# A change to a kernel

A Trainium2 kernel in raw Bass. Each change is traced through the code before it is run; then its result is given, and at the end why.

## The inputs

From the reference program:

~~~python
D_MODEL = 1024
BATCH = 1
SEQ = 512
DEPTH = 1
N_MEM = 256
CONV_CH = D_MODEL
CONV_WIDTH = 31
N_HEADS = 8
HEAD_DIM = D_MODEL // N_HEADS
ATTN_W = N_HEADS * HEAD_DIM
IDX_HEADS = 8
IDX_DIM = 64
TOPK_MAX = 256
Q_BLOCK = 128
X_HEADS = 4
X_HEAD_DIM = 128
X_W = X_HEADS * X_HEAD_DIM
D_FF = 4 * D_MODEL
EPS = 1e-6
IN_SIZES = (CONV_CH, CONV_CH, ATTN_W, ATTN_W, ATTN_W, IDX_HEADS * IDX_DIM, IDX_DIM, IDX_HEADS, D_MODEL, D_MODEL)
IN_WIDTH = sum(IN_SIZES)
ML_HEADS = 4
ML_QK = 64
ML_V = 128
ML_CONV = 4
ML_CHUNK = 64
MLA_HEADS = 8
MLA_NOPE = 64
MLA_ROPE = 32
MLA_V = 64
MLA_Q_RANK = 256
MLA_KV_RANK = 128
ROPE_THETA = 10000.0
D_FF_2 = 4 * D_MODEL
ML_WIDTH = ML_HEADS * ML_V
MLA_WIDTH = MLA_HEADS * MLA_V
MIX_WIDTH = ML_WIDTH + MLA_WIDTH
QK_COLS = 2 * ML_HEADS * ML_QK
GATE_COLS = 2 * ML_HEADS
IN_WIDTH_2 = QK_COLS + 2 * ML_WIDTH + GATE_COLS + MLA_Q_RANK + MLA_KV_RANK + MLA_ROPE
_drawn_inputs = setup_inputs
def setup_inputs(seed=0):
    out = dict(first_inputs(seed))
    for name, value in second_inputs(seed + 1).items():
        if name != "x":
            out[name + "_2"] = value
    return out
def setup_inputs(seed=0):
    import zlib
    import numpy as np
    out = dict(_drawn_inputs(seed))
    spreads = {}
    factors = {'norm_mix_g': 3.359,
     'b_gate': 8.0,
     'conv_ln_g': 5.128,
     'conv_ln_b': 5.342,
     'norm_x_g': 8.0,
     'norm_mem_g': 8.0,
     'conv_b_2': 15.195,
     'q_norm_2': 7.379,
     'kv_norm_2': 2.695,
     'norm_ffn_g': 4.187,
     'ml_head_norm_2': 7.511}
    for name, (base, spread) in spreads.items():
        noise = np.random.default_rng([zlib.crc32(name.encode()), seed]).standard_normal(out[name].shape)
        drawn = base * np.exp(spread * noise) if base else spread * noise
        out[name] = jnp.asarray(drawn.astype(out[name].dtype))
    for name, factor in factors.items():
        out[name] = (out[name] * factor).astype(out[name].dtype)
    return out
~~~

## The kernel

This version passes the check below. Parts that the changes do not touch are left out, as marked.

~~~python
from contextlib import ExitStack
import numpy as np
import concourse.bass as bass
from concourse import mybir
ALU = mybir.AluOpType
ACT = mybir.ActivationFunctionType
AX = mybir.AxisListType
F32 = mybir.dt.float32
F32R = mybir.dt.float32r
I32 = mybir.dt.int32
P = 128
D = 1024
# ... lines 13 to 33 left out
HALVES = 6
UPS = 4 * HALVES
BY_ORDER = ("L11", "S1", "S3", "S2", "L22", "L12", "S4")
SLOT = {name: n for n, name in enumerate(BY_ORDER)}
LEFT = ("L11", "L21", "L22", "L12")
SLOT["L21"] = SLOT["S1"]
M1, M5, M7, M6, M4, M2, M3 = range(7)
# ... lines 41 to 44 left out
def done_before(s, g):
    return (PARTS_DONE * HALVES + KB) * s + PARTS_DONE * g
def evac_before(s, g):
    return (PARTS_DONE * HALVES + WHOLE_STEPS + 1 + 2 * KB) * s + PARTS_DONE * g
def added_at(s, i):
    return evac_before(s, HALVES) + WHOLE_STEPS + 1 + (2 - s) * (i + 1)
def evens_first(s, g):
    return s == 1 and g < 2
def b_before(s, g):
    return (10 * HALVES + KB) * s + 10 * g
# ... lines 55 to 59 left out
def sum_at(s, j, n):
    g, p = j // 4, j // 2 % 2
    if evens_first(s, g):
        return 8 * (HALVES * s + g) + (p + n if n == 1 else 1 + 3 * p + n)
    return 8 * (HALVES * s + g) + 4 * p + n
# ... lines 65 to 135 left out
squares_added ssq_added ssqg_added start_hi start_ready start_scaled stat_ready stat_root tap_done
topk_step uq_out vm_rows wi_copied wi_turned x2_done x2_gained apart_hi apart_lo dn_sum dn_done dn_evac b_sum b_cast b_ready y_pool y_scaled y_written half_done half_rooted half_sums part_sq part_ssq qk_tanh post_tree post_sq first_w first_x
# ... lines 138 to 158 left out
def program(nc, stream, xT, memT, cols_in, consts_in, pos_in, out):
    with ExitStack() as ctx:
# ... lines 161 to 236 left out
        dn_raw = at("dn_raw", [P, 7, 1024], G0)
# ... lines 238 to 307 left out
        x_landed = [sem(f"x{i}_and_{name}_landed") for i, name in enumerate(LEFT)]
        dn_landed, LANDED_X, APART = x_landed, 16, 1
        x_again = sem("x_landed_again")
        out_landed = sem("out_landed")
        sems = {n: sem(n) for n in SEMAPHORES.split()}
        block = ctx.enter_context(nc.Block())
        def w_slot(t, slot, k, n=P):
            return t[:, slot, k * n:(k + 1) * n]
# ... lines 316 to 351 left out
        def _(sp):
# ... lines 353 to 366 left out
            def left(s, g, which):
                q = HALVES * s + g
                for name, last in zip(LEFT, (M1, M5, M4, M2)):
                    if name not in which:
                        continue
                    if g > 0:
                        sp.wait_ge(sems["dn_done"], done_before(s, g - 1) + 2 * (last + 1))
                    elif s == 0:
# ... lines 375 to 377 left out
                    sp.dma_start(dn_raw[:, SLOT[name], :], stream[CHUNKS + 4 * q + LEFT.index(name)]
                                 ).then_inc(dn_landed[LEFT.index(name)], 16)
# ... lines 380 to 387 left out
            left(0, 0, ("L11", "L21"))
            ring(CH["FF1"])
            left(0, 0, ("L22", "L12"))
            for c in range(CH["FF1"] + 1, CH["FF1"] + 4):
                ring(c)
            for g in range(HALVES):
                if g > 0:
                    left(0, g, LEFT)
                for j in range(4):
                    ring(CH["FF1"] + 4 * (g + 1) + j)
            for c in range(CH["FF1"] + UPS + 4, CH["FF2"] + 4):
                ring(c)
            left(1, 0, LEFT)
            for c in range(CH["FF2"] + 4, CH["FF2"] + 10):
                ring(c)
            left(1, 1, LEFT)
            for c in range(CH["FF2"] + 10, CH["FF2"] + 12):
                ring(c)
            for g in range(2, HALVES):
                left(1, g, LEFT)
                for j in range(4):
                    ring(CH["FF2"] + 4 * (g + 1) + j)
            for c in range(CH["FF2"] + UPS + 4, CHUNKS):
                ring(c)
            vector_adds = [j for j in range(KB) if j not in POOL_ADDS]
            for h in range(2):
                t = slice(h * HT, h * HT + HT)
                for i in range(KB):
                    if i in POOL_ADDS:
                        sp.wait_ge(sems["y_pool"], h * len(POOL_ADDS) + POOL_ADDS.index(i) + 1)
                    else:
                        sp.wait_ge(sems["y_written"], h * len(vector_adds) + vector_adds.index(i) + 1)
                    sp.dma_start(out[:, i, t], y_out[:, i, t]).then_inc(out_landed, 16)
            sp.wait_ge(out_landed, 16 * 2 * KB)
        @block.gpsimd
        def _(pool):
            nc.gpsimd.memset(conv_in[:, :, 0:PAD], 0.0).then_inc(sems["pad_zeroed"], 1)
            def remainder(c, j):
# ... lines 426 to 434 stand in the diff
                        pool.wait_ge(sems["dn_sum"], 4 * q + 3)
                    elif name == "L22":
                        pool.wait_ge(sems["dn_sum"], 4 * q + 2)
                    elif name in ("S2", "L12"):
                        pool.wait_ge(sems["dn_sum"], 4 * q + 4)
                    nc.gpsimd.tensor_tensor(dn_rest[:, n, :], dn_raw[:, n, :], dn_top[n].bitcast(F32), ALU.subtract
                                            ).then_inc(sems["apart_lo"], 1)
            last = CH["FF2"] // RING
            mix = CH["WO"] // RING
            spare = slice(NOPE + ROPE, P)
            def first_remainder(half, done):
                t = slice(half * T, half * T + T)
                nc.gpsimd.tensor_tensor(w_lo[:, 0, t], w_raw[:, 0, t], w_hi[:, 0, t].bitcast(F32), ALU.subtract
                                        ).then_inc(done, 1)
            pool.wait_ge(sems["apart_hi"], 1)
            first_remainder(0, sems["apart_lo"])
            pool.wait_ge(w_hi_done, 1)
            first_remainder(1, w_lo_done)
            pool.wait_ge(w_lo_done, RING)
            with pool.Fori(1, CH["FF1"] // RING) as i:
                for j in range(RING):
                    remainder(RING * i + j, j)
            for c in range(CH["FF1"] // RING * RING, CH["FF1"] + 4):
                remainder(c, c % RING)
            for g in range(HALVES):
                rest(0, g)
                for c in range(CH["FF1"] + 4 * (g + 1), CH["FF1"] + 4 * (g + 2)):
                    remainder(c, c % RING)
            for c in range(CH["FF1"] + UPS + 4, CH["CQ"] // RING * RING):
                remainder(c, c % RING)
            pool.wait_ge(sems["pv_done"], 4 * MLA_G)
            pool.wait_ge(w_lo_done, CH["CQ"] // RING * RING)
            nc.gpsimd.memset(qh[spare, :, :], 0.0).then_inc(sems["qk_rows_zeroed"], 1)
            pool.wait_ge(sems["qk_rows_zeroed"], 1)
# ... lines 469 to 488 left out
            def ml_lo(h):
# ... lines 490 to 492 left out
                nc.gpsimd.tensor_tensor(mix_lo[h], hml[:, h % 2, :], mix_hi[h].bitcast(F32), ALU.subtract
# ... lines 494 to 526 left out
            rest(1, 0, ("L11",))
# ... lines 528 to 532 left out
            for g in range(2, HALVES):
# ... lines 534 to 545 left out
        def _(pe):
# ... lines 547 to 552 left out
            def bank_free(o, first=None):
                if (o if first is None else first) >= DVE_FROM + RING:
                    pe.wait_ge(evac_dve, o - RING + 1 - DVE_FROM)
                elif first is not None or RING <= o <= DVE_FROM:
                    pe.wait_ge(evac_act, o - RING + 1)
            def chunk(c, slot, o, bank, hi, lo, width=T, ready=None, base=0, first=None, ks=range(KB)):
# ... lines 559 to 562 left out
                for k in ks:
                    if ready is not None:
                        pe.wait_ge(ready, base + k + 1)
                    m = three(ps[bank][:, 0:width], w_slot(w_hi, slot, k), w_slot(w_lo, slot, k),
# ... lines 567 to 569 left out
            def stage(name, n, hi, lo, width=T, ready=None, base=0):
                c0, o0 = CH[name], O[name]
                if n <= RING:
                    for j in range(n):
                        chunk(c0 + j, (c0 + j) % RING, o0 + j, (o0 + j) % RING, hi, lo, width,
                              ready if j == 0 else None, base)
                    return
                with pe.Fori(0, n // RING) as i:
                    for j in range(RING):
                        chunk(RING * i + c0 + j, (c0 + j) % RING, RING * i + (o0 + j), (o0 + j) % RING,
                              hi, lo, width, ready if j == 0 else None, base, first=o0 + j)
            def token_major(c0, o0, blocks, hi, lo, ready=None, base=0, beside=None, first=0):
                for t in range(first, RING):
                    slot = (c0 + t) % RING
                    for b in range(blocks):
# ... lines 585 to 590 left out
                        for kk in range(2):
                            k = 2 * t + kk
                            if ready is not None and b == 0:
                                pe.wait_ge(ready, base + k + 1)
                            o = ps[(o0 + b) % RING][:, :]
                            xh, xl = hi[:, k, b * P:(b + 1) * P], lo[:, k, b * P:(b + 1) * P]
                            wh, wl = w_slot(w_hi, slot, kk, T), w_slot(w_lo, slot, kk, T)
# ... lines 598 to 678 left out
                    pe.wait_ge(w_lo_done if kk else sems["apart_lo"], 1)
# ... lines 680 to 688 left out
            token_major(CH["V"], O["V"], TB, xu_hi, xu_lo, sems["start_ready"], 0, x_scales(0, (3, 2)), first=1)
            token_major(CH["V"] + 4, O["V"] + 4, TB, xu_hi, xu_lo, beside=x_scales(1, (0, 0)))
            stage("KI", 1, a_hi, a_lo, T, sems["start_ready"], KB)
            for j in range(4):
# ... lines 693 to 699 left out
                elif j == 2:
# ... lines 701 to 703 left out
            def mem_sums():
                pe.wait_ge(sems["mem_added"], 3)
                pe.wait_ge(sems["stat_root"], 1)
# ... lines 707 to 715 left out
            def mem_values(t, b):
# ... lines 717 to 730 left out
                elif b == MB - 1:
                    m.then_inc(chunk_done, 1)
            for n in range(3 * IDX_HEADS):
# ... lines 734 to 745 left out
                elif n % 3 < MB:
# ... lines 747 to 787 left out
            def x_hook(n):
                if n in X_FILLED:
                    quarter = 2 * 4 + X_FILLED.index(n)
# ... lines 791 to 794 left out
            def x_score(G, qb, o):
                h = G - X_G
                pe.wait_ge(evac_dve, O["QX"] + h + 1 - DVE_FROM)
                if h == 0 and qb < 2:
                    pe.wait_ge(sems["stat_root"], 3)
                return mm(o, qxT[:, h, qb * P:(qb + 1) * P], kxT[:, h, :])
            attend(X_G, XH, x_score, lambda G, kb: vx[:, kb, (G - X_G) * P:(G - X_G + 1) * P], x_hook)
            for j in range(XH):
                c = CH["OX"] + j
                pe.wait_ge(w_lo_done, c + 1)
                for r in range(2):
                    o = O["OX"] + 2 * j + r
                    bank_free(o)
                    for k in range(XH):
                        if j == 0 and r == 0:
                            pe.wait_ge(sems["o_ready"], X_G + k + 1)
                        m = three(ps[o % RING][:, :], w_slot(w_hi, c % RING, r * XH + k),
                                  w_slot(w_lo, c % RING, r * XH + k), xo_hi[:, k, :], xo_lo[:, k, :],
                                  k == 0, k == XH - 1)
                    if r == 0:
                        m.then_inc(sems["ox_first"], 1)
                m.then_inc(chunk_done, 1)
            def ff_up(s, j, ks=range(KB), ready=None, base=0):
                c, o = ff_chunk_at(s, j), ff_out_at(s, j)
                g = j // 4
                if g > 0 and ks[0] == 0 and up_bank(s, j) < RING:
                    pe.wait_ge(sems["dn_evac"], evac_before(s, min(g, HALVES) - 1) + 2 * (M4 + 1))
                chunk(c, c % RING, o if up_bank(s, j) < RING else None, up_bank(s, j), a_hi, a_lo, T, ready, base, ks=ks)
            def product(s, g, n, x, banks):
                q = HALVES * s + g
                pe.wait_ge(sems["apart_lo"], APART + PRODUCTS * q + n + 1)
                for h in range(2):
                    o = ps[banks[h]][:, :]
                    for p in range(2):
                        t = slice(h * P, h * P + P)
                        xh, xl = f7_hi[:, p, x, t], f7_lo[:, p, x, t]
                        wh, wl = dn_top[n][:, p * T:p * T + T], dn_rest[:, n, p * T:p * T + T]
                        mm(o, xh, wh, p == 0, False)
                        mm(o, xh, wl, False, False)
                        m = mm(o, xl, wh, False, p == 1)
                    m.then_inc(sems["dn_done"], 1)
            def ff_down(s, g):
                last, evac = 4 * g + 2, evac_before(s, g)
                if g == 0:
                    pe.wait_ge(sems["stat_root"], (4, 7)[s])
                else:
                    pe.wait_ge(sems["dn_evac"], evac_before(s, g - 1) + 2 * (M2 + 1))
                pe.wait_ge(sems["b_ready"], b_at(s, last, 1))
                product(s, g, M1, E1, (4, 5))
                if g > 0:
                    pe.wait_ge(sems["dn_evac"], evac)
                elif s == 1:
                    pe.wait_ge(evac_dve, ff_out_at(1, 6) - DVE_FROM)
                pe.wait_ge(sems["b_ready"], b_at(s, last, 2))
                product(s, g, M5, T1, (6, 7))
                pe.wait_ge(sems["b_ready"], b_at(s, last, 3))
                product(s, g, M7, T3, (0, 1))
                pe.wait_ge(sems["b_ready"], b_at(s, last, 4))
                product(s, g, M6, T2, (2, 3))
                pe.wait_ge(sems["dn_evac"], evac + 2 * (M7 + 1))
                product(s, g, M4, T4, (0, 1))
                pe.wait_ge(sems["dn_evac"], evac + 2 * (M1 + 1))
                pe.wait_ge(sems["b_ready"], b_at(s, last, 5))
                product(s, g, M2, O1, (4, 5))
                pe.wait_ge(sems["dn_evac"], evac + 2 * (M5 + 1))
                product(s, g, M3, O2, (6, 7))
            def turn_block(s, i):
                if i == 0:
                    pe.wait_ge(sems["dn_evac"], evac_before(s, HALVES) + WHOLE_STEPS)
                if i >= RING:
                    pe.wait_ge(sems["dn_evac"], added_at(s, i - RING))
                for tb in range(TB):
                    m = nc.tensor.transpose(ps[4 + i % RING][:, tb * P:(tb + 1) * P],
                                            ytok[:, tb, i * P:(i + 1) * P], ident)
                m.then_inc(sems["dn_done"], 1)
            def ff_last(s, downs):
                for j in range(KB):
                    ff_up(s, UPS + j)
                    if 2 <= j < 6:
                        turn_block(s, 2 * j - 4)
                        turn_block(s, 2 * j - 3)
                for j in range(UPS + KB, UPS + KB + downs):
                    c, o = ff_chunk_at(s, j), ff_out_at(s, j)
                    chunk(c, c % RING, o, o % RING, b_hi, b_lo, T, sems["b_ready"] if j == UPS + KB else None, b_before(s, HALVES))
# ... lines 879 to 886 left out
            for g in range(1, HALVES):
# ... lines 888 to 891 left out
            stage("CQ", 2, a_hi, a_lo, ready=sems["hg_ready"], base=2 * KB)
# ... lines 893 to 949 left out
            def values_step(tb, k):
# ... lines 951 to 963 left out
                elif k == KB - 1:
# ... lines 965 to 1074 left out
            def wo_step(j, i):
                c, o, k = CH["WO"] + j, O["WO"] + j, order[i]
                if i == 0:
# ... lines 1078 to 1080 left out
                    elif j == 1:
# ... lines 1082 to 1086 left out
                elif j == 0:
# ... lines 1088 to 1150 left out
                mm(ps[STAT][:, :], ones, mixed[:, 0, :]).then_inc(sems["post_summed"], 1)
# ... lines 1152 to 1175 left out
            for g in range(2, HALVES):
# ... lines 1177 to 1221 left out
        def _(act):
            A = nc.scalar
            rounded = [0]
            def round_chunk(c, slot, turn):
                act.wait_ge(raw_landed[slot], 16 * turn)
                if not isinstance(c, int) or c >= RING:
                    act.wait_ge(chunk_done, c - (RING - 1))
                A.copy(w_hi[:, slot, :], w_raw[:, slot, :]).then_inc(w_hi_done, 1)
# ... lines 1230 to 1234 left out
            def root(n, dst, bank, scale, width=T, sums=None):
# ... lines 1236 to 1239 left out
                A.activation(dst, ps[bank][:, 0:width], ACT.Sqrt, bias=eps, scale=scale).then_inc(sems["stat_root"], 1)
# ... lines 1241 to 1454 left out
            def top(s, g, *names):
                q = HALVES * s + g
                for name in names:
                    n = SLOT[name]
                    if name in LEFT:
                        act.wait_ge(dn_landed[LEFT.index(name)], LANDED_X + 16 * (q + 1))
                    else:
                        act.wait_ge(sems["dn_sum"], 4 * q + {"S3": 1, "S1": 2, "S2": 3, "S4": 4}[name])
                    if g > 0:
                        act.wait_ge(sems["dn_done"], done_before(s, g - 1) + 2 * (n + 1))
                    else:
                        act.wait_ge(chunk_done, CH[NAME[s]])
                    A.copy(dn_top[n], dn_raw[:, n, :]).then_inc(sems["apart_hi"], 1)
# ... lines 1468 to 1472 left out
            def even_casts(s, j):
                f, p = 32 * s + j, j // 2 % 2
                act.wait_ge(sems["f_sq"], f + 1)
                if j >= 4:
                    act.wait_ge(sems["dn_done"], done_before(s, j // 4))
# ... lines 1478 to 1489 left out
            def ff_half(s, g):
# ... lines 1491 to 1493 left out
                top(s, g, "S2", "L22")
                square_up(s, j + 1)
                odd_casts(s, j + 1)
                top(s, g, "L12", "S4")
# ... lines 1498 to 1502 left out
            def ff_last(s, last, beside=None, downs=KB):
                for j in range(UPS, UPS + KB + downs):
# ... lines 1505 to 1508 left out
                    if i < KB:
                        f = 32 * s + j
                        act.wait_ge(evac_dve, o + 1 - DVE_FROM)
                        if i >= 2:
                            act.wait_ge(sems["b_ready"], b_before(s, HALVES) + i - 1)
# ... lines 1514 to 1519 left out
            def rotary(j):
                if j == 0:
                    act.wait_ge(sems["dn_done"], done_before(0, HALVES))
# ... lines 1523 to 1528 left out
            top(0, 0, "L11", "S1", "S3")
            root(3, rstd[:, :], STAT, 1.0 / D)
            ff_half(0, 0)
            for g in range(1, HALVES):
                top(0, g, "L11", "S1", "S3")
# ... lines 1534 to 1541 left out
            A.activation(sq[:, 0, :], sq[:, 0, :], ACT.Sqrt, bias=eps).then_inc(sems["stat_root"], 1)
# ... lines 1543 to 1685 left out
            def wo_square(n):
# ... lines 1687 to 1690 left out
                elif n % WO_HALF == WO_HALF - 1:
# ... lines 1692 to 1735 left out
            top(1, 0, "L11")
# ... lines 1737 to 1744 left out
            root(9, rstd[:, :], STAT, 1.0 / D, sums=(sems["post_summed"], 1))
            top(1, 0, "S1", "S3")
            odd_casts(1, 1)
            top(1, 0, "S2")
            odd_casts(1, 3)
            top(1, 0, "L22", "L12", "S4")
# ... lines 1751 to 1753 left out
            top(1, 1, "L11")
            even_casts(1, 4)
            top(1, 1, "S1", "S3")
# ... lines 1757 to 1759 left out
            top(1, 1, "S2")
            square_up(1, 7)
            odd_casts(1, 7)
            top(1, 1, "L22", "L12", "S4")
            round_to(CH["FF2"] + 11 - AHEAD)
            for g in range(2, HALVES):
                top(1, g, "L11", "S1", "S3")
# ... lines 1767 to 1782 left out
        def _(dve):
# ... lines 1784 to 1786 left out
            def inverse(n, t):
                dve.wait_ge(sems["stat_root"], n + 1)
# ... lines 1789 to 1798 left out
            def out_lo(G):
                o, hi, lo = out_of(G)
                dve.wait_ge(sems["o_hi"], G + 1)
                V.tensor_tensor(lo, o, hi.bitcast(F32), ALU.subtract).then_inc(sems["o_ready"], 1)
# ... lines 1803 to 1833 left out
            def split_x(k):
                dve.wait_ge(sems["start_hi"], KB + k + 1)
                V.tensor_tensor(a_lo[:, k, :], x_raw[:, k, :], a_hi[:, k, :].bitcast(F32), ALU.subtract
# ... lines 1837 to 1847 left out
            def weights_lo(c):
# ... lines 1849 to 1851 left out
                V.tensor_tensor(w_lo[:, j, :], w_raw[:, j, :], w_hi[:, j, :].bitcast(F32), ALU.subtract
                                ).then_inc(w_lo_done, 1)
            for k in range(KB):
# ... lines 1855 to 1857 left out
                V.scalar_tensor_tensor(out=xu_lo[:, k, :], in0=x_raw[:, k, :], scalar=col("norm_mix_g", k),
                                       in1=xu_hi[:, k, :].bitcast(F32), op0=ALU.mult, op1=ALU.subtract
# ... lines 1860 to 1873 left out
            for k in range(KB):
                dve.wait_ge(sems["start_hi"], 2 * KB + k + 1)
                V.scalar_tensor_tensor(out=mem_lo[:, k, :], in0=mem_raw[:, k, :], scalar=col("norm_mem_g", k),
                                       in1=mem_hi[:, k, :].bitcast(F32), op0=ALU.mult, op1=ALU.subtract
                                       ).then_inc(sems["start_ready"], 1)
            low, high = slice(0, IDX_DIM), slice(IDX_DIM, 2 * IDX_DIM)
            def split_queries(j):
                dve.wait_ge(evac_act, O["QI"] + j + 1)
                bank = ps_of(O["QI"] + j)
                for n, (own, other) in enumerate(((low, high), (high, low))):
                    V.tensor_tensor(qi_parts[other, 2 * j + n, :], bank[own, :],
                                    qi_parts[own, 2 * j + n, :].bitcast(F32), ALU.subtract
# ... lines 1886 to 1890 left out
            for n, own in enumerate((low, high)):
                V.tensor_tensor(ki_lo[own, n, :], ps_of(O["KI"])[low, :], ki_hi[low, :].bitcast(F32), ALU.subtract
# ... lines 1893 to 1937 left out
            dve.wait_ge(sems["stat_root"], 2)
# ... lines 1939 to 2044 left out
            def split_conv(k):
                dve.wait_ge(sems["ln_hi"], k + 1)
                V.tensor_tensor(b_lo[:, k, :], conv_io[:, k, :], b_hi[:, k, :].bitcast(F32), ALU.subtract
# ... lines 2048 to 2058 left out
            for j in range(KB):
# ... lines 2060 to 2065 left out
                V.tensor_tensor(a_lo[:, j, :], gate_c[:, j, :], a_hi[:, j, :].bitcast(F32), ALU.subtract
# ... lines 2067 to 2072 left out
                if i == 0:
                    V.tensor_copy(ssq[:, :], sq[:, 0, :]).then_inc(sems["ssq_added"], 1)
                else:
                    dve.wait_ge(sems["ssq_added"], n)
                    V.tensor_tensor(ssq[:, :], ssq[:, :], sq[:, i % 2, :], ALU.add).then_inc(sems["ssq_added"], 1)
            def split_residual(hset, i, gain, hi, lo):
                dve.wait_ge(sems["hg_hi"], KB * (min(hset, 3)) + i + 1)
                V.scalar_tensor_tensor(out=lo[:, i, :], in0=res[:, i, :], scalar=gain,
                                       in1=hi[:, i, :].bitcast(F32), op0=ALU.mult, op1=ALU.subtract
                                       ).then_inc(sems["hg_ready"], 1)
            def accumulate(o, t, i, own=True):
                if own:
                    dve.wait_ge(evac_dve, o - DVE_FROM)
                V.tensor_tensor(t[:, i, :], ps_of(o), t[:, i, :], ALU.add).then_inc(evac_dve, 1)
            dve.wait_ge(x_again, 16)
            for j in range(KB):
                dve.wait_ge(chunk_done, CH["MX"] + j + 1)
                accumulate(O["MX"] + j, res, j, False)
                split_residual(0, j, col("norm_x_g", j), b_hi, b_lo)
                add_square(0, j)
            inverse(2, rstd[:, :])
            def x_queries(h):
                dve.wait_ge(chunk_done, CH["QX"] + h + 1)
                V.tensor_tensor(qxT[:, h, :], ps[(3, 0, 1, 3)[h]][:, :], rstd[:, :], ALU.mult).then_inc(evac_dve, 1)
            def x_hook(n):
                if n % 4 == 1 and n // 4 + 1 < XH:
                    x_queries(n // 4 + 1)
            x_queries(0)
            attend(X_G, XH, x_hook)
            for j in range(KB):
                if j % 2 == 0:
                    dve.wait_ge(sems["ox_first"], j // 2 + 1)
                else:
                    dve.wait_ge(chunk_done, CH["OX"] + j // 2 + 1)
# ... lines 2107 to 2141 stand in the diff
                if f >= 2:
                    dve.wait_ge(sems["f_sq"], f - 1)
                V.tensor_scalar(ff_t[:, j % 2, :], ps[up_bank(s, j)][:, :], 0.0, None, ALU.max).then_inc(evac_dve, 1)
            def even_block(s, j):
                f, p = 32 * s + j, j // 2 % 2
                block_f = ff_f[:, j % 4, :]
                dve.wait_ge(sems["f_sq"], f + 1)
                if j >= 4:
                    dve.wait_ge(sems["b_ready"], b_at(s, j - 4, 5))
                V.tensor_tensor(t1_of(p), block_f[:, HT:T], block_f[:, 0:HT], ALU.subtract
                                ).then_inc(sems["b_sum"], 1)
            def even_lo(s, j):
                p = j // 2 % 2
                dve.wait_ge(sems["b_cast"], b_at(s, j, 1))
                V.tensor_tensor(f7_lo[:, p, E1, :], ff_f[:, j % 4, 0:HT], f7_hi[:, p, E1, :].bitcast(F32), ALU.subtract
                                ).then_inc(sems["b_ready"], 1)
                dve.wait_ge(sems["b_cast"], b_at(s, j, 2))
                V.tensor_tensor(f7_lo[:, p, T1, :], t1_of(p), f7_hi[:, p, T1, :].bitcast(F32), ALU.subtract
                                ).then_inc(sems["b_ready"], 1)
            def odd_block(s, j):
                f, p = 32 * s + j, j // 2 % 2
                even_f, odd_f = ff_f[:, (j - 1) % 4, :], ff_f[:, j % 4, :]
                dve.wait_ge(sems["f_sq"], f + 1)
                if j >= 3:
                    dve.wait_ge(sems["b_ready"], b_at(s, j - 2, 5))
                V.tensor_tensor(comb[:, 1, :], odd_f[:, HT:T], even_f[:, HT:T], ALU.subtract).then_inc(sems["b_sum"], 1)
                V.tensor_tensor(comb[:, 2, :], odd_f[:, HT:T], t1_of(p), ALU.subtract).then_inc(sems["b_sum"], 1)
                dve.wait_ge(sems["b_sum"], sum_at(s, j, 3))
                V.tensor_tensor(comb[:, 3, :], odd_f[:, 0:HT], comb[:, 2, :], ALU.subtract).then_inc(sems["b_sum"], 1)
                dve.wait_ge(sems["b_cast"], b_at(s, j, 3))
                V.tensor_tensor(f7_lo[:, p, T3, :], comb[:, 1, :], f7_hi[:, p, T3, :].bitcast(F32), ALU.subtract
                                ).then_inc(sems["b_ready"], 1)
                dve.wait_ge(sems["b_cast"], b_at(s, j, 4))
                V.tensor_tensor(f7_lo[:, p, T2:T4 + 1, :], comb[:, 2:4, :], f7_hi[:, p, T2:T4 + 1, :].bitcast(F32),
                                ALU.subtract).then_inc(sems["b_ready"], 1)
                dve.wait_ge(sems["b_cast"], b_at(s, j, 5))
                V.tensor_tensor(f7_lo[:, p, O1:O2 + 1, :], odd_f.rearrange("p (h t) -> p h t", h=2),
                                f7_hi[:, p, O1:O2 + 1, :].bitcast(F32), ALU.subtract).then_inc(sems["b_ready"], 1)
            def take(s, g, n, dst, banks):
                for h in range(2):
                    dve.wait_ge(sems["dn_done"], done_before(s, g) + 2 * n + h + 1)
                    bank = ps[banks[h]][:, :]
                    if g == 0:
                        V.tensor_copy(dst[h], bank).then_inc(sems["dn_evac"], 1)
                    else:
                        dve.wait_ge(sems["dn_evac"], evac_before(s, g - 1) + 2 * n + h + 1)
                        V.tensor_tensor(dst[h], bank, dst[h], ALU.add).then_inc(sems["dn_evac"], 1)
            low, high = slice(0, T), slice(T, D)
            y11 = [ytok[:, h, low] for h in range(2)]
            y12 = [ytok[:, 2 + h, low] for h in range(2)]
            y21 = [ytok[:, h, high] for h in range(2)]
            y22 = [ytok[:, 2 + h, high] for h in range(2)]
            a1_part, a5_part, u2_part = ([x[:, h, :] for h in range(2)] for x in (a1, a5, u2))
            def take_products(s, g):
                take(s, g, M1, a1_part, (4, 5))
                take(s, g, M5, a5_part, (6, 7))
                take(s, g, M7, y22, (0, 1))
                take(s, g, M6, u2_part, (2, 3))
                take(s, g, M4, y21, (0, 1))
                take(s, g, M2, y11, (4, 5))
                take(s, g, M3, y12, (6, 7))
            def ff_half(s, g):
                j = 4 * g
# ... lines 2205 to 2211 stand in the diff
                even_block(s, j + 2)
                even_lo(s, j + 2)
                evict_up(s, j + 3)
                odd_block(s, j + 3)
                take_products(s, g)
            def ff_whole(s):
                top, end = slice(0, 2), slice(2, 4)
                def whole(n, dst, src):
                    dve.wait_ge(sems["dn_evac"], evac_before(s, HALVES) + n)
                    V.tensor_tensor(dst, dst, src, ALU.add).then_inc(sems["dn_evac"], 1)
                whole(0, u2[:, :, :], a1[:, :, :])
                whole(0, ytok[:, top, low], a1[:, :, :])
                whole(1, a5[:, :, :], u2[:, :, :])
                whole(3, ytok[:, end, low], a5[:, :, :])
                whole(3, u2[:, :, :], ytok[:, end, high])
                whole(5, ytok[:, top, high], u2[:, :, :])
                whole(5, ytok[:, end, high], a5[:, :, :])
                V.tensor_tensor(r2[:, :], rstd[:, :], rstd[:, :], ALU.mult).then_inc(sems["dn_evac"], 1)
            def add_turned(s, i):
                bank = ps[4 + i % RING][:, :]
                dve.wait_ge(sems["dn_done"], done_before(s, HALVES) + i + 1)
                if i == 0:
                    dve.wait_ge(sems["dn_evac"], evac_before(s, HALVES) + WHOLE_STEPS + 1)
                if s == 1:
                    V.tensor_tensor(ffy[:, i, :], bank, r2[:, :], ALU.mult).then_inc(sems["dn_evac"], 1)
                    return
                if i > 0:
                    dve.wait_ge(sems["dn_evac"], added_at(0, i - 1))
                V.tensor_tensor(y_part[:, :], bank, r2[:, :], ALU.mult).then_inc(sems["dn_evac"], 1)
                dve.wait_ge(sems["dn_evac"], added_at(0, i) - 1)
                V.tensor_tensor(res[:, i, :], res[:, i, :], y_part[:, :], ALU.add).then_inc(sems["dn_evac"], 1)
            def ff_last(s, dst, last, beside=None, downs=KB):
                for j in range(UPS, UPS + KB + downs):
                    o, i = ff_out_at(s, j), j - UPS
# ... lines 2246 to 2249 left out
                    if i < KB:
# ... lines 2251 to 2256 left out
                        dve.wait_ge(sems["b_cast"], b_before(s, HALVES) + i + 1)
                        V.tensor_tensor(b_lo[:, i, :], ff_f[:, i % 2, :], b_hi[:, i, :].bitcast(F32), ALU.subtract
# ... lines 2259 to 2267 left out
            def last_ff1(i):
                split_residual(2, i, g2g[:, i:i + 1], a_hi, a_lo)
                add_square(2, i)
                dve.wait_ge(sems["res_sqg"], i + 1)
                if i == 0:
                    V.tensor_copy(ssq_g[:, :], sq_g[:, :]).then_inc(sems["ssqg_added"], 1)
                else:
                    dve.wait_ge(sems["ssqg_added"], i)
                    V.tensor_tensor(ssq_g[:, :], ssq_g[:, :], sq_g[:, :], ALU.add).then_inc(sems["ssqg_added"], 1)
            rr = slice(NOPE, NOPE + ROPE)
            ang, kq = angle[:, 0, :], angle[:, 1, :]
            cosT, sinT = ropet[:, 0, :], ropet[:, 1, :]
            def stepwise(ins, n):
                ins.then_inc(sems["rope_step"], 1)
                dve.wait_ge(sems["rope_step"], n)
            def rotary(j):
                if j == 4:
                    dve.wait_ge(sems["late_landed"], 16)
                    stepwise(V.tensor_copy(ang, posi[:, :]), 1)
                    stepwise(V.tensor_scalar(ang, ang, con("misc", 1, INV_COL), None, ALU.mult), 2)
                if 4 < j < 7:
                    dst, turn_off, off = ((sinT, 0.0, 0.0), (cosT, 0.25, float(np.pi / 2)))[j - 5]
                    n = 2 + 6 * (j - 5)
                    stepwise(V.tensor_scalar(kq, ang, 1.0 / TWO_PI, turn_off, ALU.mult, ALU.add), n + 1)
                    stepwise(V.tensor_scalar(kq, kq, ROUND, ROUND, ALU.add, ALU.subtract), n + 2)
                    src = ang
                    for i, part in enumerate((PI_HI, PI_MID, PI_LO)):
                        stepwise(V.scalar_tensor_tensor(out=dst, in0=kq, scalar=-part, in1=src, op0=ALU.mult,
                                                        op1=ALU.add), n + 3 + i)
                        src = dst
                    stepwise(V.tensor_scalar(dst, dst, off, PI_SAFE, ALU.add, ALU.min), n + 6)
                    V.tensor_scalar(dst, dst, -PI_SAFE, None, ALU.max).then_inc(sems["angles"], 1)
                if j == 2 * KB - 1:
                    dve.wait_ge(sems["sines"], 2)
# ... lines 2302 to 2316 stand in the diff
            rt = ssq
            inverse(4, rstd[:, :])
            V.tensor_tensor(sq[:, 0, :], rstd[:, :], rstd[:, :], ALU.mult).then_inc(sems["rt_step"], 1)
            dve.wait_ge(sems["rt_step"], 1)
            dve.wait_ge(sems["stat_ready"], 6)
            V.scalar_tensor_tensor(out=sq[:, 0, :], in0=ps[5][:, :], scalar=1.0 / D, in1=sq[:, 0, :],
                                   op0=ALU.mult, op1=ALU.mult).then_inc(sems["rt_step"], 1)
            inverse(5, sq[:, 0, :])
            V.tensor_tensor(rt[:, :], sq[:, 0, :], rstd[:, :], ALU.mult).then_inc(sems["rt_step"], 1)
            dve.wait_ge(sems["rt_step"], 3)
            for i in range(2):
                dve.wait_ge(chunk_done, CH["CQ"] + i + 1)
                V.tensor_tensor(cq[:, i, :], ps_of(O["CQ"] + i), rt[:, :], ALU.mult).then_inc(evac_dve, 1)
            dve.wait_ge(chunk_done, CH["CKV"] + 1)
            V.tensor_tensor(cq[:, 2, :], ps_of(O["CKV"]), rt[:, :], ALU.mult).then_inc(evac_dve, 1)
            dve.wait_ge(chunk_done, CH["KR"] + 1)
            V.tensor_tensor(krT[:, :], ps_of(O["KR"]), rt[:, :], ALU.mult).then_inc(evac_dve, 1)
            dve.wait_ge(sems["rt_turned"], 1)
            V.tensor_copy(rtcol[:, :], ps[6][:, 0:T:P]).then_inc(sems["rt_step"], 1)
            V.memset(qk_in[:, :, 0:ML_TAPS - 1], 0.0).then_inc(sems["rt_step"], 1)
            dve.wait_ge(sems["rt_step"], 5)
            def qk_out(j):
                dve.wait_ge(chunk_done, CH["QK"] + j + 1)
                V.tensor_tensor(qk_in[:, j, ML_TAPS - 1:], ps_of(O["QK"] + j), rt[:, :], ALU.mult
                                ).then_inc(evac_dve, 1)
            def qk_tap(pair, k):
                for e, j in enumerate((pair, pair + 2)):
                    if k == 0:
                        dve.wait_ge(evac_dve, O["QK"] + j + 1 - DVE_FROM)
                    x, w = qk_in[:, j, k:k + T], col("conv_w_2", j * ML_TAPS + k)
                    if k == 0:
                        V.tensor_scalar(qk_ml[:, j, :], x, w, col("conv_b_2", j), ALU.mult, ALU.add
                                        ).then_inc(sems["ml_conv"], 1)
                    else:
                        dve.wait_ge(sems["ml_conv"], 2 * ML_TAPS * pair + 2 * (k - 1) + e + 1)
# ... lines 2352 to 2360 left out
            for i in range(3):
                dve.wait_ge(sems["cn_hi_done"], i + 1)
                V.tensor_tensor(cn_lo[:, i, :], cq[:, i, :], cn_hi[:, i, :].bitcast(F32), ALU.subtract
# ... lines 2364 to 2367 left out
            def chained(ins):
                ins.then_inc(sems["row_step"], 1)
# ... lines 2370 to 2381 left out
            chained(V.tensor_tensor(gt[g4, 1, :], gt[g4, 1, :], gt[g4, 2, :], ALU.subtract))
# ... lines 2383 to 2525 left out
            def pair_lo(p):
                dve.wait_ge(sems["o_hi"], MLA_G + p + 1)
                V.tensor_tensor(mix_lo[ML_HEADS + p], ps[2][:, :], mix_hi[ML_HEADS + p].bitcast(F32), ALU.subtract
# ... lines 2529 to 2531 left out
            chained(V.tensor_tensor(gt[g4, 0, :], gt[g4, 0, :], gt[g4, 3, :], ALU.subtract))
# ... lines 2533 to 2593 left out
            def post_split(h, j):
                t = slice(h * HT, h * HT + HT)
                dve.wait_ge(sems["hg_hi"], KB * (3 + h) + j + 1)
                V.scalar_tensor_tensor(out=a_lo[:, j, t], in0=res[:, j, t], scalar=col("norm_pre_mlp_2", j),
                                       in1=a_hi[:, j, t].bitcast(F32), op0=ALU.mult, op1=ALU.subtract
# ... lines 2599 to 2613 left out
            post_scale(0, 0)
            post_scale(0, 1)
            post_scale(0, 2)
            post_split(0, 0)
            post_scale(0, 3)
            weights_lo(CH["FF2"] + 1)
            post_split(0, 1)
            wo_out(4)
            post_scale(0, 4)
            post_split(0, 2)
            wo_out(5)
            post_scale(0, 5)
            post_split(0, 3)
            wo_add(4)
            post_scale(0, 6)
            post_split(0, 4)
            post_scale(0, 7)
            post_split(0, 5)
            weights_lo(CH["FF2"] + 2)
            post_split(0, 6)
            post_split(0, 7)
            half_spread(1, 2)
            post_scale(1, 0)
            post_scale(1, 1)
            for j in range(2, KB):
                post_scale(1, j)
                post_split(1, j - 2)
            post_split(1, KB - 2)
            post_split(1, KB - 1)
            post_tree(0)
            post_tree(1)
            evict_up(1, 0)
            evict_up(1, 1)
            even_block(1, 0)
# ... lines 2648 to 2684 stand in the diff
                _, a, b = PARTS[n]
                if n in LAST_PART:
                    return
                dve.wait_ge(sems["part_sq"], len(WO_PARTS) + n + 1)
                if n == 0:
                    V.tensor_copy(ssq[:, :], sq[:, 0, :]).then_inc(sems["part_ssq"], 1)
                else:
                    dve.wait_ge(sems["part_ssq"], WO_ADDED + added(n - 1))
                    V.tensor_tensor(ssq[:, a:b], ssq[:, a:b], sq[:, n % 2, a:b], ALU.add
                                    ).then_inc(sems["part_ssq"], 1)
            def end_out(n):
                j, a, b = PARTS[n]
                o = O["FF2"] + UPS + KB + n
                if n < KB:
                    dve.wait_ge(sems["half_done"], WO_HALF + n - WHOLE + 1)
                else:
                    dve.wait_ge(chunk_done, CHUNKS - KB + j + 1)
                dve.wait_ge(evac_dve, o - DVE_FROM)
                V.tensor_tensor(ffy[:, j, a:b], ps[o % RING][:, a:b], ffy[:, j, a:b], ALU.add).then_inc(evac_dve, 1)
            def scale_end(h, k):
                t = slice(h * HT, h * HT + HT)
                if k == 0:
                    dve.wait_ge(sems["scales_ready"], 4 + h)
                V.scalar_tensor_tensor(out=ffy[:, k, t], in0=ffy[:, k, t], scalar=col("norm_post_mlp_2", k),
                                       in1=ps[(5, 7)[h]][:, t], op0=ALU.mult, op1=ALU.mult
                                       ).then_inc(sems["y_scaled"], 1)
            def add_last(h, k):
                t = slice(h * HT, h * HT + HT)
                if k not in POOL_ADDS:
                    dve.wait_ge(sems["y_scaled"], h * KB + k + 1)
                    V.tensor_tensor(y_out[:, k, t], ffy[:, k, t], res[:, k, t], ALU.add).then_inc(sems["y_written"], 1)
            ff_last(1, ffy, add_part, downs=WHOLE)
            for n in range(WHOLE, KB):
                end_out(n)
# ... lines 2719 to 2747 left out
def _stream(i):
# ... lines 2749 to 2782 left out
    def feed_forward(up, down):
        for g in range(HALVES):
# ... lines 2785 to 2825 left out
def _packed(i):
    c = np.zeros((P, NCOLS), np.float32)
    for name, n in COLS:
        if name == "conv_w":
            c[:, COL[name]:COL[name] + n] = i[name][0].reshape(TAPS, KB, P).transpose(2, 1, 0).reshape(P, n)
        elif name == "conv_w_2":
            c[:, COL[name]:COL[name] + n] = i[name][0].reshape(ML_TAPS, 4, P).transpose(2, 1, 0).reshape(P, n)
        elif name == "b_gates_2":
# ... lines 2834 to 2874 left out
~~~

## The check

Each version is built for the chip and then run in the instruction-level simulator with its race detector on. The run must end, and the outputs must be finite and agree with the reference within bounds. A version can fail by a data race, a semaphore race, a deadlock, NaN or inf, wrong values, a read of memory that it has not written, or a refusal by the build. The simulator fills memory that was never written with NaN and refuses most reads of bytes that still belong to an earlier tile.

## Change 1, to the kernel above

~~~diff
--- before.py
+++ after.py
@@ -426,9 +426,44 @@
                 pool.wait_ge(w_hi_done, c + 1)
                 nc.gpsimd.tensor_tensor(w_lo[:, j, :], w_raw[:, j, :], w_hi[:, j, :].bitcast(F32),
                                         ALU.subtract).then_inc(w_lo_done, 1)
+            def left_sum(s, g, name):
+                q = HALVES * s + g
+                base = done_before(s, g - 1)
+                def slot(name):
+                    return dn_raw[:, SLOT[name], :]
+                def landed(name):
+                    pool.wait_ge(dn_landed[LEFT.index(name)], LANDED_X + 16 * (q + 1))
+                if name == "S3":
+                    landed("L11")
+                    landed("L21")
+                    if g > 0:
+                        pool.wait_ge(sems["dn_done"], base + 2 * (M7 + 1))
+                    ins = nc.gpsimd.tensor_tensor(slot("S3"), slot("L11"), slot("L21"), ALU.subtract)
+                elif name == "S1":
+                    landed("L22")
+                    pool.wait_ge(sems["dn_sum"], 4 * q + 1)
+                    ins = nc.gpsimd.tensor_tensor(slot("S1"), slot("L21"), slot("L22"), ALU.add)
+                elif name == "S2":
+                    if g > 0:
+                        pool.wait_ge(sems["dn_done"], base + 2 * (M6 + 1))
+                    pool.wait_ge(sems["dn_sum"], 4 * q + 2)
+                    ins = nc.gpsimd.tensor_tensor(slot("S2"), slot("S1"), slot("L11"), ALU.subtract)
+                else:
+                    landed("L12")
+                    if g > 0:
+                        pool.wait_ge(sems["dn_done"], base + 2 * (M3 + 1))
+                    pool.wait_ge(sems["dn_sum"], 4 * q + 3)
+                    ins = nc.gpsimd.tensor_tensor(slot("S4"), slot("L12"), slot("S2"), ALU.subtract)
+                ins.then_inc(sems["dn_sum"], 1)
             def rest(s, g, names=BY_ORDER):
                 q = HALVES * s + g
                 for name in names:
+                    if name == "L11":
+                        left_sum(s, g, "S3")
+                        left_sum(s, g, "S1")
+                        left_sum(s, g, "S2")
+                    elif name == "S2":
+                        left_sum(s, g, "S4")
                     n = SLOT[name]
                     pool.wait_ge(sems["apart_hi"], APART + PRODUCTS * q + n + 1)
                     if name in ("L11", "S1"):
@@ -2107,35 +2142,6 @@
                 accumulate(O["OX"] + j, res, j)
                 split_residual(1, j, col("norm_ffn_g", j), a_hi, a_lo)
                 add_square(1, j)
-            def left_sum(s, g, name):
-                q = HALVES * s + g
-                base = done_before(s, g - 1)
-                def slot(name):
-                    return dn_raw[:, SLOT[name], :]
-                def landed(name):
-                    dve.wait_ge(dn_landed[LEFT.index(name)], LANDED_X + 16 * (q + 1))
-                if name == "S3":
-                    landed("L11")
-                    landed("L21")
-                    if g > 0:
-                        dve.wait_ge(sems["dn_done"], base + 2 * (M7 + 1))
-                    ins = V.tensor_tensor(slot("S3"), slot("L11"), slot("L21"), ALU.subtract)
-                elif name == "S1":
-                    landed("L22")
-                    dve.wait_ge(sems["dn_sum"], 4 * q + 1)
-                    ins = V.tensor_tensor(slot("S1"), slot("L21"), slot("L22"), ALU.add)
-                elif name == "S2":
-                    if g > 0:
-                        dve.wait_ge(sems["dn_done"], base + 2 * (M6 + 1))
-                    dve.wait_ge(sems["dn_sum"], 4 * q + 2)
-                    ins = V.tensor_tensor(slot("S2"), slot("S1"), slot("L11"), ALU.subtract)
-                else:
-                    landed("L12")
-                    if g > 0:
-                        dve.wait_ge(sems["dn_done"], base + 2 * (M3 + 1))
-                    dve.wait_ge(sems["dn_sum"], 4 * q + 3)
-                    ins = V.tensor_tensor(slot("S4"), slot("L12"), slot("S2"), ALU.subtract)
-                ins.then_inc(sems["dn_sum"], 1)
             def evict_up(s, j):
                 f = 32 * s + j
                 dve.wait_ge(chunk_done, ff_chunk_at(s, j) + 1)
@@ -2205,7 +2211,6 @@
                 evict_up(s, j)
                 even_block(s, j)
                 even_lo(s, j)
-                left_sum(s, g, "S4")
                 evict_up(s, j + 1)
                 odd_block(s, j + 1)
                 evict_up(s, j + 2)
@@ -2302,15 +2307,9 @@
                     V.tensor_scalar(sinT, sinT, con("misc", 1, SIGN_COL), None, ALU.mult
                                     ).then_inc(sems["rope_step"], 1)
             dve.wait_ge(sems["gains_ready"], 2)
-            left_sum(0, 0, "S3")
-            left_sum(0, 0, "S1")
-            left_sum(0, 0, "S2")
             ff_half(0, 0)
             inverse(3, rstd[:, :])
             for g in range(1, HALVES):
-                left_sum(0, g, "S3")
-                left_sum(0, g, "S1")
-                left_sum(0, g, "S2")
                 ff_half(0, g)
             ff_whole(0)
             ff_last(0, res, last_ff1, rotary)
@@ -2648,37 +2647,26 @@
             even_lo(1, 0)
             evict_up(1, 2)
             evict_up(1, 3)
-            left_sum(1, 0, "S3")
-            left_sum(1, 0, "S1")
             even_block(1, 2)
             even_lo(1, 2)
             odd_block(1, 1)
-            left_sum(1, 0, "S2")
             odd_block(1, 3)
-            left_sum(1, 0, "S4")
             evict_up(1, 4)
             evict_up(1, 5)
             dve.wait_ge(sems["stat_root"], 9)
             V.reciprocal(rstd[:, :], rstd[:, :]).then_inc(sems["rstd_ready"], 1)
             take_products(1, 0)
             dve.wait_ge(sems["rstd_ready"], 11)
-            left_sum(1, 1, "S3")
-            left_sum(1, 1, "S1")
             even_block(1, 4)
             even_lo(1, 4)
             evict_up(1, 6)
             even_block(1, 6)
             even_lo(1, 6)
             odd_block(1, 5)
-            left_sum(1, 1, "S2")
             evict_up(1, 7)
             odd_block(1, 7)
-            left_sum(1, 1, "S4")
             take_products(1, 1)
             for g in range(2, HALVES):
-                left_sum(1, g, "S3")
-                left_sum(1, g, "S1")
-                left_sum(1, g, "S2")
                 ff_half(1, g)
             ff_whole(1)
             def add_part(n):
~~~

### Trace

1. Hunks, in order.
 - Pool, before `rest`: a new `left_sum(s, g, name)` writes `dn_raw` slots S3=2, S1=1 (also L21), S2=3 and S4=6, waits on `dn_landed`, `dn_done` and `dn_sum`, and increments `dn_sum`.
 - Pool, inside `rest`: S3, S1, S2 before the L11 remainder, and S4 before the S2 remainder.
 - Vector: the same function is deleted.
 - Vector `ff_half`: the S4 call is deleted.
 - Vector layer 0: the S3, S1, S2 calls for every g are deleted.
 - Vector layer 1: all calls for g = 0, 1 and for the later loop are deleted.

2. Legality. The operands are `[P, 1024]` fp32 slices of `dn_raw`, an SBUF tensor that Pool already reads in `rest`. No operand is in PSUM, which the Trainium skill says GpSimd cannot reach. Add and subtract on fp32 are ordinary `tensor_tensor` work. No allocation changes.

3. Counts on `dn_sum`. With q = 6s+g, each whole set of names contains L11 once and S2 once, so there are four increments per q, in the order S3, S1, S2, S4.
 - q=0 gives 1, 2, 3, 4; q=3 gives 13 to 16; q=11 gives 45 to 48.
 - ACT `top` waits `{"S3": 1, "S1": 2, "S2": 3, "S4": 4}` plus 4q, which is the same numbering.
 - All increments come from one engine. Each of S1, S2 and S4 waits for the one before. The next q's S3 comes after the L12 or S2 remainder, which waited for 4q+4.
 - For s=1, g=0 the set is split: `rest(1, 0, ("L11",))`, then left-out lines. The remaining names must be there, since `apart_lo` needs seven increments per q. No count can be met by a different increment.

4. Read-after-write between Pool instructions. The skill's GPSIMD page says consecutive Pool instructions are not a barrier between the Q7 cores, so each dependency is checked.
 - S1 overwrites L21 in slot 1, which S3 reads: S1 waits `dn_sum` 4q+1.
 - S2 reads S1: it waits 4q+2. S4 reads S2: it waits 4q+3.
 - The L11 and S1 remainders wait 4q+3; the S3 remainder follows them on the same queue, so its data is already complete. S2 and L12 wait 4q+4, and S4 comes after them.
 Every edge has a semaphore.

5. Can a load overwrite a slot that a sum still reads? `left` for g+1 waits for product M1 before L11, M5 before L21, M4 before L22 and M2 before L12. Product M1 waits for `apart_lo` of the L11 remainder, which followed S2, the last sum to read L11. L22 is read by S1, and its remainder waits 4q+2. L12 is read by S4, and its remainder waits 4q+4. The chain from sum to remainder to product to load holds with the sums on Pool.

6. Can a sum overwrite a slot that ACT or Pool still reads from the previous group? For g=1, s=0, base is `done_before(0, 0)` = 0.
 - S3 waits M7=2: `dn_done` 6. S2 waits M6=3: 8. S4 waits M3=6: 14.
 - Each product waited for `apart_lo` of its slot, and that remainder waited for `apart_hi`, so both readers have finished. The middle group g=3 and the last g=5 repeat this at base 28 and 56.
 S1 writes slot 1 only after the L21 load has landed, and that load waited for M5.

7. Does Pool wait on itself through another engine? At the L11 remainder Pool formerly waited for `dn_sum` 4q+3, which needed landed L11, L21, L22, M7 and M6 of g-1. At the S2 remainder it waited for 4q+4, which needed landed L12 and M3. The new explicit waits are these same conditions at the same places or only slightly earlier.
 - ACT at `top(0, g, "L11", "S1", "S3")` needs 4q+2 and 4q+1; Pool issues both before its first `apart_hi` wait.
 - S4 now comes after the L11, S1 and S3 remainders, whose `apart_hi` needs nothing from S4. ACT asks for S4 last.
 - PE's products of g-1 need remainders of g-1, which precede on Pool. The loads of g need only `dn_done` of g-1.
 No cycle appears.

8. Start of layer 0. Vector wrote S3 after `gains_ready` and all OX residual work; Pool now has no such position. Could slot 2 or 3, placed at `G0`, still hold attention data? Pool first ran `remainder` up to chunk FF1+3, waiting `w_hi_done` FF1+4; ACT rounded that chunk after `chunk_done` reached FF1. So every matmul before FF1 has finished, OX included, with the ACT and Vector work feeding it. That orders the new writes after PE's readers.

9. Start of layer 1. Here `if g > 0` skips the `dn_done` waits. Slots 2, 3 and 6 of the last layer-0 group were read by Pool and by ACT; Pool itself waited for that ACT copy, and later remainders before CQ wait through `w_hi_done` on `chunk_done` values that PE raises after the last layer-0 products.
 The other occupants of `G0` between the layers are in left-out lines. Formerly S3 followed Vector's `evict_up(1, 3)`; now its own waits are only for the landed L11 and L21. Those loads write the same allocation and come after `ring(CH["FF2"] + 3)`, with the layer-1 wait of `left` left out. The remainder itself still waits for `apart_hi`, hence for `chunk_done` at FF2. A Vector or ACT reader of slots 2 and 3 in that span cannot be shown or excluded by the printed lines; the loads into slots 0, 1, 4 and 5 already ran that early.

10. What else did the deleted Vector waits protect? `f7_lo` writes follow `b_cast`, and the even cast waits `dn_done` at `done_before(s, j // 4)`, so PE has finished with the old group. `comb` and `t1_of` are guarded by `b_ready`; `take` waits `dn_done` itself. For g > 0 the `dn_top` copies wait `dn_done` of their product. None leaned on `landed` or on the sums' position.

11. Weighing. Semaphore counts, in-place S1, Pool's own dependencies and slot reuse all close. The riskiest access is the early S3/S2 write at s=1, g=0, ordered by the landed loads of the same allocation; its residual doubt is a data race on an aliased buffer. The forecast is a pass.

Verdict before the run: it passes the check (chance of passing: 77 in 100).

### Result

The version failed with a data race.

~~~text
PsumBankConflict: PSUM bank conflict (core 0): PE WRITE(bank4) and the earlier Activation READ(bank4) both use PSUM bank 4, partitions 0-31, and nothing orders them: the earlier instruction is Activation instruction #883 and engine PE is only synchronized with Activation instructions through #881.
Prior Instruction I-11212 : ACT Activation wait:S[post_summed]>=1 out=[dt.float32@rstd_66_set:[[512, 128], [1, 512]]] in=[dt.float32@bank4_set:[[512, 128], [1, 512]], dt.float32@consts_75_set+896:[[904, 128], [1, 1]], 0.0009765625, 0] func=ActivationFunctionType.Sqrt  update:S[stat_root]++1
Current Instruction I-7356 :  PE Matmult wait:S[apart_lo]>=44 out=[dt.float32@bank4_set:[[512, 128], [1, 512]]] in=[dt.float32r@dn_first_119_set:[[4096, 128], [1, 512]], dt.float32r@f7_hi_114_set:[[3584, 128], [1, 128]]] start_tensor_calc=True stop_tensor_calc=False tile_size=(128, 128) tile_position=(0, 0) 
~~~

## Trying a fix

The message pairs `root(9, ...)` on ACT, #883, which reads bank 4 after `post_summed`, with PE's first matmul of `product(1, 0, M1, E1, (4, 5))`: 1 + 7*6 + 0 + 1 = 44 on `apart_lo`. PE knows ACT only through #881.

Before the change, Pool's L11 remainder waited for `dn_sum` 27, which Vector raised at `left_sum(1, 0, "S2")`, after `odd_block(1, 1)`. That block waits for the casts of `odd_casts(1, 1)`, queued behind `root(9)`. Moving S2 to Pool cut this chain. The remaining `b_ready` wait covers only `even_lo(1, 2)`, before `odd_block(1, 1)`, and `stat_root` 7 is too low.

PE has to wait past the root before M1. The `b_ready` count of T3 in `odd_block(1, 1)` restores the old order from printed lines. For g > 0, M1 follows the previous group's evictions; s = 0 waits for `stat_root` 4.

~~~diff
--- before.py
+++ after.py
@@ -876,4 +876,6 @@
                     pe.wait_ge(sems["dn_evac"], evac_before(s, g - 1) + 2 * (M2 + 1))
                 pe.wait_ge(sems["b_ready"], b_at(s, last, 1))
+                if s == 1 and g == 0:
+                    pe.wait_ge(sems["b_ready"], b_at(s, 1, 3))
                 product(s, g, M1, E1, (4, 5))
                 if g > 0:
~~~

The T3 remainder follows a cast that ACT issues after `root(9)`, so its `b_ready` count orders M1 behind the bank 4 read. Vector reaches it before `take_products(1, 0)`, and the old S2 already demanded it, so no new cycle arises. The body of `b_at` is left out, but Vector uses the same arguments for that cast. The remaining risk is a second lost order between the layers, such as an early sum over an aliased slot. Chance of passing: 85 in 100.

The patched version passed the check.

The run confirms that M1 of layer 1, group 0 needed an order after root 9; it was not run on a chip. The patch cures the fault with more order than bank 4 needs: M1 also waits for T3's cast and Vector's subtraction. "covers only `even_lo(1, 2)`" and the place of T3 in the `b_ready` count rest on the left-out body of `b_at`, likely but not printed. That `odd_casts(1, 1)` makes the T3 cast and raises its `b_cast` count rests on its left-out body too. All sums stay on Pool.

## Why change 1 failed

The rule is the message's, and the Trainium skill's page "PSUM — Partial Sum Buffer" agrees: a PE write and an ACT read in one bank and quadrant at the same time raise an error. An early matmul would also replace the sum that the root reads. On a chip the kernel can thus fail or compute wrong values (not run). Before the change, only Vector's place in the `dn_sum` chain ordered this matmul after root 9.

The trace in hindsight. Step 10 asked the right question and left the answer incomplete. "None leaned on `landed` or on the sums' position" speaks only for the SBUF buffers and `take` that it lists; the step never asked which PE product the sums' place on Vector's queue had delayed. Step 7 likewise called the new waits "these same conditions at the same places or only slightly earlier", but the old `dn_sum` wait also carried everything that Vector had passed before S2.

Step 9 noticed the earlier start at s=1, g=0 but followed only aliased bytes of `dn_raw`, and left PSUM out. Step 11 repeated this: the only doubt it kept was a data race on an aliased buffer.

The check was available. In `ff_down`, `pe.wait_ge(sems["stat_root"], (4, 7)[s])` stands before the product that writes banks 4 and 5. For layer 0 the 4 matches `root(3, ...)` on `STAT`. For layer 1 the printed `root(9, ..., STAT, ...)` stands after `top(1, 0, "L11")` on ACT, and Vector waits for 9 before its reciprocal of that result. The value of `STAT` is left out, and the message is what shows that it is bank 4. Given that, comparing 7 with 9 shows that the M1 product needs its order after root 9 from somewhere else once S2 is off Vector. The patched version takes it from `b_ready`.

To carry over. When a semaphore increment moves to another engine, list what the old engine had already waited for at that point, and check that each consumer of the chain, PSUM writers included, still gets whatever part of that order it needs, from a wait of its own or through another chain of waits.
